# A change to a kernel

A Trainium2 kernel in Tile for eight cores. Each change is traced through the code before it is run; then its result is given, and at the end why.

## The inputs

From the reference program:

~~~python
D_MODEL = 2048
BATCH = 1
SEQ = 256
DEPTH = 2
N_MIXERS = 2
EPS = 1e-6
DA_HEADS = 8
DA_HEAD_DIM = 128
DA_V_DIM = 2 * DA_HEAD_DIM
DA_QK_WIDTH = DA_HEADS * 2 * DA_HEAD_DIM
DA_V_WIDTH = DA_HEADS * DA_V_DIM
ROPE_THETA = 500000.0
ROPE_DIM = DA_HEAD_DIM // 4
Q_BLOCK = 128
SSM_D_INNER = 2 * D_MODEL
SSM_HEAD_DIM = 64
SSM_HEADS = SSM_D_INNER // SSM_HEAD_DIM
SSM_GROUPS = 8
SSM_HPG = SSM_HEADS // SSM_GROUPS
SSM_D_STATE = 128
SSM_CONV = 4
SSM_CHUNK = 128
SSM_CONV_DIM = SSM_D_INNER + 2 * SSM_GROUPS * SSM_D_STATE
SSM_IN_DIM = SSM_D_INNER + SSM_CONV_DIM + SSM_HEADS
D_FF = 4 * D_MODEL
N_ATTN_LAYERS = (DEPTH + 1) // 2
N_SSM_LAYERS = DEPTH // 2
kernel_name = "hybrid_diffattn_mamba2_sqrelu"
_drawn_inputs = setup_float32
def setup_float32(seed: int = 0) -> dict:
    key = jax.random.key(0)
    ks = jax.random.split(key, 20)
    f32 = jnp.float32
    nrm = lambda k, shape, scale: jax.random.normal(k, shape, f32) * scale
    dt0 = jnp.exp(jax.random.uniform(ks[11], (N_SSM_LAYERS, SSM_HEADS), f32, math.log(1e-3), math.log(1e-1)))
    return {
        "x": nrm(ks[0], (BATCH, SEQ, D_MODEL), 1.0),
        "mixer_norm": 1.0 + nrm(ks[1], (DEPTH, D_MODEL), 0.02),
        "mlp_norm": 1.0 + nrm(ks[2], (DEPTH, D_MODEL), 0.02),
        "attn_w_qkv": nrm(ks[3], (N_ATTN_LAYERS, D_MODEL, 2 * DA_QK_WIDTH + DA_V_WIDTH), D_MODEL ** -0.5),
        "attn_q_norm": 1.0 + nrm(ks[4], (N_ATTN_LAYERS, DA_HEAD_DIM), 0.02),
        "attn_k_norm": 1.0 + nrm(ks[5], (N_ATTN_LAYERS, DA_HEAD_DIM), 0.02),
        "attn_lambda": nrm(ks[6], (N_ATTN_LAYERS, 4, DA_HEAD_DIM), 0.1),
        "attn_subln": 1.0 + nrm(ks[7], (N_ATTN_LAYERS, DA_V_DIM), 0.02),
        "attn_w_o": nrm(ks[8], (N_ATTN_LAYERS, DA_V_WIDTH, D_MODEL), DA_V_WIDTH ** -0.5),
        "ssm_w_in": nrm(ks[9], (N_SSM_LAYERS, D_MODEL, SSM_IN_DIM), D_MODEL ** -0.5),
        "ssm_conv_w": nrm(ks[10], (N_SSM_LAYERS, SSM_CONV, SSM_CONV_DIM), SSM_CONV ** -0.5),
        "ssm_conv_b": nrm(ks[12], (N_SSM_LAYERS, SSM_CONV_DIM), 0.02),
        "ssm_dt_bias": dt0 + jnp.log(-jnp.expm1(-dt0)),
        "ssm_a_log": jnp.log(jax.random.uniform(ks[13], (N_SSM_LAYERS, SSM_HEADS), f32, 1.0, 16.0)),
        "ssm_d": 1.0 + nrm(ks[14], (N_SSM_LAYERS, SSM_HEADS), 0.02),
        "ssm_norm": 1.0 + nrm(ks[15], (N_SSM_LAYERS, SSM_D_INNER), 0.02),
        "ssm_w_out": nrm(ks[16], (N_SSM_LAYERS, SSM_D_INNER, D_MODEL), SSM_D_INNER ** -0.5),
        "mlp_w1": nrm(ks[17], (DEPTH, D_MODEL, D_FF), D_MODEL ** -0.5),
        "mlp_w2": nrm(ks[18], (DEPTH, D_FF, D_MODEL), D_FF ** -0.5),
    }
def setup_float32(seed=0):
    import zlib
    import numpy as np
    out = dict(_drawn_inputs(seed))
    spreads = {}
    factors = {'attn_q_norm': 3.415,
     'attn_k_norm': 3.028,
     'attn_subln': 3.479,
     'ssm_conv_b': 4.205,
     'ssm_d': 8.0,
     'ssm_norm': 5.602}
    for name, (base, spread) in spreads.items():
        noise = np.random.default_rng([zlib.crc32(name.encode()), seed]).standard_normal(out[name].shape)
        drawn = base * np.exp(spread * noise) if base else spread * noise
        out[name] = __import__('jax').numpy.asarray(drawn.astype(out[name].dtype))
    for name, factor in factors.items():
        out[name] = (out[name] * factor).astype(out[name].dtype)
    return out
def setup_inputs():
    return {k: jnp.asarray(v).astype(jnp.bfloat16) for k, v in setup_float32(0).items()}
~~~

## The kernel

This version passes the check below. Parts that the changes do not touch are left out, as marked.

~~~python
import math
import ml_dtypes
import numpy as np
import concourse.bass as bass
from concourse import mybir
ALL = ("core_a", "core_b", "hbm")
BF = mybir.dt.bfloat16
F32 = mybir.dt.float32
F32R = mybir.dt.float32r
ACT = mybir.ActivationFunctionType
ALU = mybir.AluOpType
GROUPS = [list(range(8))]
EPS = 1e-6
NEG = -1.0e30
LAM0 = 0.8 - 0.6 * math.exp(0.0)
def input_shard_spec():
    return {
        "attn_w_o": (None, ALL, None),
        "ssm_w_out": (None, ALL, None),
        "mlp_w1": (None, None, ALL),
        "ssm_norm": (None, ALL),
        "ssm_dt_bias": (None, ALL),
        "ssm_a_log": (None, ALL),
        "ssm_d": (None, ALL),
    }
# ... lines 26 to 38 left out
def kernel(tc, ins, outs):
# ... lines 40 to 52 left out
    ):
        def mm_tile(shape=(128, 512), dt=F32):
            return pmm.tile(list(shape), dt, name="mm")
        def fill_tile(shape=(128, 512), dt=F32):
            return pfill.tile(list(shape), dt, name="fl")
        clock = [0.0]
        pending = []
        def tick(ns):
            clock[0] += ns
            while True:
                due = [e for e in pending if e[0] <= clock[0]]
                if not due:
                    return
                e = min(due, key=lambda e: e[0])
                pending.remove(e)
                e[1]()
        def later(ns, fn):
            e = [clock[0] + ns, fn]
            pending.append(e)
            return e
        def force(e):
            if e in pending:
                pending.remove(e)
                e[1]()
        def co(ns, gen):
            def step():
                w = next(gen, None)
                if w is not None:
                    later(w, step)
            later(ns, step)
        def settle():
            while pending:
                e = min(pending, key=lambda e: e[0])
                pending.remove(e)
                e[1]()
        def drive(gen):
            for ns in gen:
                tick(ns)
        def take(gen, ns):
            while ns > 0:
                w = next(gen, None)
                if w is None:
                    return
                ns -= w
                tick(w)
        def chain(*gens):
            for g in gens:
                yield from g() if callable(g) else g
        def aux_tile(shape=(128, 512), dt=F32):
            return paux.tile(list(shape), dt, name="aux")
        cb = cp.tile([128, cb_np.shape[1]], BF, name="cb")
        ident, mask_qk, tri, gt = [cb[:, 128 * j:128 * j + 128] for j in range(4)]
        sel = cb[:, 512:528]
        fills = cp.tile([128, 2, 128], BF, name="fills")
        inv_d, ones = fills[:, 0], fills[:, 1]
        x_d = ins["x"][0]
        xt = [ap_.tile([128, 2048], BF, name=f"xt{h}", tag="g") for h in range(2)]
        def load_x(h, engs):
            n = 2048 // len(engs)
            for j, eng in enumerate(engs):
                eng.dma_start(out=xt[h][:, n * j:n * j + n], in_=x_d[128 * h:128 * h + 128, n * j:n * j + n])
        vrows = cp.tile([32, 128], BF, name="vrows")
        nc.scalar.dma_start(out=vrows[:], in_=ins["mixer_norm"].rearrange("l (c p) -> (l c) p", p=128))
        nc.scalar.dma_start(out=cb[:, 0:128], in_=cb_d[:, 0:128])
        brow = ap_.tile([1, 6, 128], BF, name="brow", tag="send")
# ... lines 118 to 125 left out
        def wload(out, in_, paced=3):
            d = nc.sync.dma_start(out=out, in_=in_)
            if paced and len(wloads) >= paced:
                tc.add_manual_dep(d.ins, wloads[-paced].ins.name, sync_info, reason="pace")
            wloads.append(d)
            return d
        def kp(ap):
            return ap.rearrange("(k p) f -> p k f", p=128)
        wqk = wp.tile([128, 16, 512], BF, name="wqk", tag="wz")
        wv = wp.tile([128, 16, 256], BF, name="wv", tag="wv")
        wq_d = kp(ins["attn_w_qkv"][0])
        for k0, k1, j in ((0, 4, 1), (0, 4, 0), (4, 8, 1), (4, 8, 0), (8, 12, 1), (8, 12, 0), (12, 16, 1), (12, 14, 0), (14, 16, 0)):
            ks = slice(k0, k1)
            wload(wqk[:, ks, 256 * j:256 * j + 256], wq_d[:, ks, bass.ds(pid * 256 + 2048 * j, 256)], paced=0)
        csf = cp.tile([128, 2, 64], F32, name="csf")
        nc.sync.dma_start(out=csf[:], in_=cs_d[:, :].rearrange("p (h c) -> p h c", h=2))
# ... lines 142 to 147 left out
        wo = wp.tile([128, 2, 2048], BF, name="wo", tag="wo")
# ... lines 149 to 153 left out
        vrowsm = ap_.tile([32, 128], BF, name="vrowsm", tag="cbT", bufs=1)
        nc.gpsimd.dma_start(out=vrowsm[:], in_=ins["mlp_norm"].rearrange("l (c p) -> (l c) p", p=128))
        vrows2 = cp.tile([36, 128], BF, name="vrows2")
# ... lines 157 to 163 left out
            nc.gpsimd.dma_start(out=vrows2[r:r + rows, :], in_=src)
        for t in range(4):
            nc.gpsimd.dma_start(out=vrows2[14 + 4 * t:18 + 4 * t, :], in_=cw[t, bass.ds(gpid * 512, 512)].rearrange("(c p) -> c p", p=128))
        cbd = ins["ssm_conv_b"]
        nc.gpsimd.dma_start(out=vrows2[30:34, :], in_=cbd[0, bass.ds(gpid * 512, 512)].rearrange("(c p) -> c p", p=128))
        nc.gpsimd.dma_start(out=vrows2[34:35, :], in_=cbd[:, bass.ds(gpid * 128 + 4096, 128)])
        nc.gpsimd.dma_start(out=vrows2[35:36, :], in_=cbd[:, bass.ds(gpid * 128 + 5120, 128)])
        vidx.update({"subln": 64, "snorm": 66, "cwB": 70, "cwC": 74, "cw": 78, "cbias": 94})
        x_own_t = wp.tile([16, 2, 2048], BF, name="xown", tag="wxs")
        x_own = [x_own_t[:, h] for h in range(2)]
        for h in range(2):
            nc.gpsimd.dma_start(out=x_own[h], in_=x_d[bass.ds(gpid * 16 + 128 * h, 16), :])
        xg = wp.tile([128, 16, 256], BF, name="xg", tag="wbc")
        w1 = [None, None]
        w2 = [None, None]
        def load_mlp(l, paced):
            w1[l] = wp.tile([128, 16, 1024], BF, name="w1")
            w2[l] = wp.tile([128, 8, 2048], BF, name="w2")
            d1, d2 = kp(ins["mlp_w1"][l]), kp(ins["mlp_w2"][l])
            for f in range(4):
                for kg in range(4):
                    ks = slice(4 * kg, 4 * kg + 4)
                    yield wload(w1[l][:, ks, 256 * f:256 * f + 256], d1[:, ks, 256 * f:256 * f + 256], paced)
            for j in range(4):
                for k in range(0, 8, 2):
                    yield wload(w2[l][:, k:k + 2, 512 * j:512 * j + 512], d2[:, bass.ds(pid * 8 + k, 2), 512 * j:512 * j + 512], paced)
        mlp0 = load_mlp(0, 4)
        def load_mlp0(n, gate=None):
            for i in range(n):
                d = next(mlp0, None)
                if i < 4 and gate is not None and d is not None:
                    tc.add_manual_dep(d.ins, gate.ins.name, sync_info, reason="gate")
        load_mlp0(4)
        eps_t = cp.tile([128, 1], F32, name="eps_t")
        warm = cp.tile([128, 128], BF, name="warm")
        nc.vector.memset(warm[:], 0.0)
        wps = aux_tile()
        for _ in range(6):
            nc.tensor.matmul(wps[:], lhsT=warm[:], rhs=warm[:].unsqueeze(1).broadcast_to([128, 4, 128]), start=True, stop=True)
        nc.vector.memset(eps_t[:], EPS)
        nc.vector.memset(ones, 1.0)
        nc.vector.memset(inv_d, 1.0 / 2048)
        xbc = cp.tile([128, 6, 259], BF, name="xbc")
        nc.vector.memset(xbc[:, :, 0:3], 0.0)
        identf = cp.tile([128, 128], F32R, name="identf")
        nc.vector.tensor_copy(identf[:], ident)
        vec = cp.tile([128, 128], F32, name="vec")
        vps = aux_tile((128, 32), BF)
        nc.tensor.transpose(vps[:], vrows[:], ident[:32, :32])
        nc.vector.tensor_copy(vec[:, 0:32], vps[:])
        def vcol(key, c=0):
            return vec[:, vidx[key] + c:vidx[key] + c + 1]
        def rsqrt_act(out, in_, scale):
            nc.scalar.activation(out, in_, ACT.Ln, bias=eps_t[:out.shape[0]], scale=scale)
            nc.scalar.activation(out, out, ACT.Exp, scale=-0.5)
        rx = [None, None]
        rx2 = [None, None]
        ssx = [cp.tile([128, 8], F32, name=f"ssx{h}") for h in range(2)]
        def x_prep(h, j):
            junk = ap_.tile([128, 1024], BF, name="junk", tag="recv")
            nc.scalar.activation(junk[:], xt[h][:, 1024 * j:1024 * j + 1024], ACT.Square, accum_out=ssx[h][:, j:j + 1])
        lrx = [None, None]
        def x_prep2(h):
            rx[h], lrx[h] = ssx[h][:, 2:3], ssx[h][:, 3:4]
            nc.vector.tensor_tensor(rx[h], ssx[h][:, 0:1], ssx[h][:, 1:2], ALU.add)
            nc.scalar.activation(lrx[h], rx[h], ACT.Ln, bias=eps_t[:], scale=1.0 / 2048)
            nc.scalar.activation(rx[h], lrx[h], ACT.Exp, scale=-0.5)
        def x_prep3(h):
            rx2[h] = ssx[h][:, 4:5]
            nc.vector.tensor_scalar(rx2[h], rx[h], rx[h], 1.0 / 128, ALU.mult, ALU.mult)
            nc.vector.tensor_scalar_mul(lrx[h], lrx[h], -0.5)
        def x_transpose(h, g, tp):
            for j in range(4):
                c = 4 * g + j
                nc.tensor.transpose(tp[:, j], xt[h][:, 128 * c:128 * c + 128], ident)
        def x_gain(h, g, tp):
            gain = vec[:, vidx[("mix", 0)] + 4 * g:vidx[("mix", 0)] + 4 * g + 4]
            nc.vector.tensor_tensor(xg[:, 4 * g:4 * g + 4, 128 * h:128 * h + 128], tp[:], gain.unsqueeze(2).broadcast_to([128, 4, 128]), ALU.mult)
        for g in range(4):
            tp = (mm_tile if g % 2 else aux_tile)((128, 4, 128), BF)
            x_transpose(0, g, tp)
            x_gain(0, g, tp)
        x_prep(0, 0)
        x_prep(0, 1)
        x_prep2(0)
        x_prep3(0)
        ps_qk, ps_v = [None, None], [None, None]
        gqk = cp.tile([128, 2, 128], F32, name="gqk")
        bcv = ap_.tile([128, 4, 128], BF, name="bcv", tag="send")
        for i, (c0, n) in enumerate(((0, 2), (2, 4))):
            bps = aux_tile((128, n, 128))
            nc.tensor.matmul(bps[:], lhsT=ones[0:1], rhs=brow[:, c0:c0 + n], start=True, stop=True)
            if i == 0:
                nc.vector.tensor_scalar_mul(gqk[:, 0], bps[:, 0], 128 ** -0.5)
                nc.vector.tensor_copy(gqk[:, 1], bps[:, 1])
            else:
                nc.vector.tensor_copy(bcv[:], bps[:])
        def qk_a():
            pq, pk = fill_tile((128, 256)), fill_tile((128, 256))
            ps_qk[0] = (pq[:], pk[:])
            for kg in range(4):
                for ps, j in ((pk, 1), (pq, 0)):
                    for k in range(4 * kg, 4 * kg + 4):
                        nc.tensor.matmul(ps[:], lhsT=xg[:, k, 0:128], rhs=wqk[:, k, 256 * j:256 * j + 256], start=k == 0, stop=k == 15)
        def qk_gen(h):
            ps = fill_tile()
            ps_qk[h] = (ps[:, 0:256], ps[:, 256:512])
            for k in range(16):
                nc.tensor.matmul(ps[:], lhsT=xg[:, k, 128 * h:128 * h + 128], rhs=wqk[:, k], start=k == 0, stop=k == 15)
                yield 263
        vtile = fill_tile()
        def v_gen(h):
            ps_v[h] = vtile[:, 256 * h:256 * h + 256]
            for k in range(16):
                nc.tensor.matmul(ps_v[h], lhsT=xg[:, k, 128 * h:128 * h + 128], rhs=wv[:, k], start=k == 0, stop=k == 15)
                yield 131
        qk_a()
        vA = v_gen(0)
        def v_a(n):
            for _ in range(n):
                next(vA, None)
        lsum = cp.tile([128, 2], F32, name="lsum")
        lexp = cp.tile([128, 2], F32, name="lexp")
        nlam = cp.tile([128, 1], F32, name="nlam")
        def lam_a():
            ljunk = ap_.tile([128, 128], F32, name="ljunk", tag="t1", bufs=1)
            for c in range(2):
                nc.vector.scalar_tensor_tensor(ljunk[:], bcv[:, 2 * c], 1.0, bcv[:, 2 * c + 1], ALU.mult, ALU.mult, accum_out=lsum[:, c:c + 1])
            nc.scalar.activation(lexp[:], lsum[:], ACT.Exp)
        def lam_b():
            nc.vector.tensor_tensor(nlam[:], lexp[:, 1:2], lexp[:, 0:1], ALU.subtract)
            nc.vector.tensor_scalar_add(nlam[:], nlam[:], -LAM0)
        sgain = cp.tile([128, 2], F32, name="sgain")
        h_own = [None, None]
        def vec_rest():
            vp = aux_tile((128, 68), BF)
            nc.tensor.transpose(vp[:, 0:32], vrowsm[:], ident[:32, :32])
            nc.tensor.transpose(vp[:, 32:68], vrows2[:], ident[:36, :36])
            return vp
        def vec_rest2(vp):
            nc.vector.tensor_copy(vec[:, 32:100], vp[:])
            nc.vector.tensor_scalar_mul(sgain[:], vec[:, vidx["subln"]:vidx["subln"] + 2], 1.0 - LAM0)
        def own_residual(h):
            tp = aux_tile((128, 16, 16), BF)
            for c in range(16):
                nc.tensor.transpose(tp[:, c], x_own[h][:, 128 * c:128 * c + 128], ident[:16, :16])
            h_own[h] = ap_.tile([128, 16, 16], F32, name=f"hown{h}", bufs=2)
            nc.vector.tensor_copy(h_own[h][:], tp[:])
        kT = cp.tile([128, 2, 256], F32R, name="kT")
        vt = cp.tile([128, 2, 256], BF, name="vt")
        def attn_pre(h):
            ssq = ap_.tile([128, 4], F32, name="ssq")
            sj = ap_.tile([128, 2, 128], F32, name="sj", tag="xw", bufs=1)
            r4 = ap_.tile([128, 4], F32, name="r4")
            qn = ap_.tile([128, 4, 128], F32R, name="qn", tag="b2", bufs=4)
            for j in (1, 0):
                ps, cs = ps_qk[h][j], slice(2 * j, 2 * j + 2)
                def mult():
                    nc.vector.tensor_tensor(qn[:, 2 * j:2 * j + 2], ps.rearrange("p (c b) -> p c b", c=2), gqk[:, j:j + 1].broadcast_to([128, 2, 128]), ALU.mult)
                mult()
                for c in range(2):
                    nc.scalar.activation(sj[:, c], ps[:, 128 * c:128 * c + 128], ACT.Square, accum_out=ssq[:, 2 * j + c:2 * j + c + 1])
                nc.scalar.activation(r4[:, cs], ssq[:, cs], ACT.Ln, bias=eps_t[:], scale=rx2[h])
                nc.scalar.activation(r4[:, cs], r4[:, cs], ACT.Exp, scale=-0.5, bias=lrx[h])
            t1 = ap_.tile([128, 4, 32], F32, name="t1", bufs=1)
            t2 = ap_.tile([128, 4, 32], F32, name="t2", bufs=1)
            cosb = csf[:, h, 0:32].unsqueeze(1).broadcast_to([128, 4, 32])
            nsin = csf[:, h, 32:48].unsqueeze(1).broadcast_to([128, 4, 16])
            psin = csf[:, h, 48:64].unsqueeze(1).broadcast_to([128, 4, 16])
            nc.vector.tensor_tensor(t2[:, :, 0:16], qn[:, :, 16:32], nsin, ALU.mult)
            nc.vector.tensor_tensor(t2[:, :, 16:32], qn[:, :, 0:16], psin, ALU.mult)
            nc.vector.tensor_tensor(t1[:], qn[:, :, 0:32], cosb, ALU.mult)
            nc.vector.tensor_tensor(qn[:, :, 0:32], t1[:], t2[:], ALU.add)
            for c in range(2, 4):
                nc.vector.tensor_scalar_mul(qn[:, c], qn[:, c], r4[:, c:c + 1])
            return qn, r4
        def attn_v(h):
            nc.scalar.activation(vt[:, h], ps_v[h], ACT.Copy, scale=rx[h])
        def nop():
            pass
        def attn_core(h, qr, r4, hooks, res, **out_kw):
            hook = lambda name: hooks.get(name, nop)()
            yield 0
            nk = h + 1
            tq, tk = aux_tile((128, 2, 128), F32R), aux_tile((128, 2, 128), F32R)
            for c in range(2):
                nc.tensor.transpose(tq[:, c], qr[:, c], identf[:])
            for c in range(2):
                nc.tensor.transpose(tk[:, c], qr[:, 2 + c], identf[:])
            qT = ap_.tile([128, 2, 128], F32R, name="qT", bufs=1)
            nc.vector.tensor_copy(qT[:], tq[:])
            nc.scalar.copy(kT[:, :, 128 * h:128 * h + 128], tk[:])
            hook("pre_scores")
            sc = mm_tile()
            scv = sc[:].rearrange("p (c k) -> p c k", c=2)
            for c in range(2):
                nc.tensor.matmul(scv[:, c, 0:128 * nk], lhsT=qT[:, c], rhs=kT[:, c, 0:128 * nk], start=True, stop=False, skip_group_check=True)
                nc.tensor.matmul(scv[:, c, 128 * h:128 * h + 128], lhsT=ident, rhs=mask_qk, start=False, stop=True, skip_group_check=True)
            hook("post_scores")
            nmax = ap_.tile([128, 2], F32, name="nmax")
            nc.vector.reduce_max(nmax[:], scv[:, :, 0:128 * nk], axis=mybir.AxisListType.X, negate=True)
            nc.vector.tensor_tensor(nmax[:], nmax[:], r4[:, 0:2], ALU.mult)
            pe = ap_.tile([128, 2, 256], F32, name="pexp", tag="b2", bufs=4)
            psm = ap_.tile([128, 2], F32, name="psm")
            for c in range(2):
                nc.scalar.activation(pe[:, c, 0:128 * nk], scv[:, c, 0:128 * nk], ACT.Exp, bias=nmax[:, c:c + 1], scale=r4[:, c:c + 1], accum_out=psm[:, c:c + 1])
            hook("exp")
            rs = ap_.tile([128, 2], F32, name="rs")
            nc.vector.reciprocal(rs[:], psm[:])
            lr0 = ap_.tile([128, 1], F32, name="lr0")
            nc.scalar.activation(lr0[:], rs[:, 0:1], ACT.Ln)
            hook("post_sum")
            rho = ap_.tile([128, 1], F32, name="rho")
            nc.vector.tensor_scalar(rho[:], psm[:, 0:1], rs[:, 1:2], nlam[:], ALU.mult, ALU.mult)
            am = ap_.tile([128, 256], BF, name="am", bufs=1)
            nc.vector.scalar_tensor_tensor(am[:, 0:128 * nk], pe[:, 1, 0:128 * nk], rho[:], pe[:, 0, 0:128 * nk], ALU.mult, ALU.add)
            r02 = ap_.tile([128, 1], F32, name="r02")
            hook("pre_aT")
            tp2 = aux_tile((128, 2, 128), BF)
            for j in range(nk):
                nc.tensor.transpose(tp2[:, j], am[:, 128 * j:128 * j + 128], ident)
            aT = ap_.tile([128, 2, 128], BF, name="aT", bufs=1)
            nc.vector.tensor_copy(aT[:, 0:nk], tp2[:, 0:nk])
            nc.vector.tensor_scalar(r02[:], rs[:, 0:1], rs[:, 0:1], 1.0 / 256, ALU.mult, ALU.mult)
            hook("pre_o")
            op = [aux_tile((128, 128)) for _ in range(2)]
            for v in range(2):
                for j in range(nk):
                    nc.tensor.matmul(op[v][:], lhsT=vt[:, j, 128 * v:128 * v + 128], rhs=aT[:, j], start=j == 0, stop=j == nk - 1)
            oT = ap_.tile([128, 2, 128], BF, name="oT")
            osq = ap_.tile([128, 2, 128], BF, name="osq", bufs=1)
            nc.vector.tensor_scalar_mul(oT[:, 0], op[0][:], sgain[:, 0:1])
            nc.scalar.activation(oT[:, 1], op[1][:], ACT.Copy, scale=sgain[:, 1:2])
            for v in range(2):
                nc.scalar.activation(osq[:, v], op[v][:], ACT.Square)
            hook("pre_out")
            def rr_fn():
                sp = aux_tile((128, 1))
                for v in range(2):
                    nc.tensor.matmul(sp[:], lhsT=osq[:, v], rhs=ones[:, 0:1], start=v == 0, stop=v == 1)
                rr = ap_.tile([128, 1], F32, name="rr")
                nc.scalar.activation(rr[:], sp[:], ACT.Ln, bias=eps_t[:], scale=r02[:])
                nc.scalar.activation(rr[:], rr[:], ACT.Exp, scale=-0.5, bias=lr0[:])
                return rr[:]
            yield from tok_out(res, [oT[:, k] for k in range(2)], lambda k: wo[:, k], rr_fn, **out_kw)
        def tok_out(res, lts, wv_, scale_fn=None, tile4=mm_tile, tile=mm_tile, after=None):
            send = ap_.tile([128, 2048], BF, name="send")
            n = len(lts)
            scale = None
            for j in range(4):
                ps = tile() if j < 3 else tile4()
                for k in range(n):
                    nc.tensor.matmul(ps[:], lhsT=lts[k], rhs=wv_(k)[:, 512 * j:512 * j + 512], start=k == 0, stop=k == n - 1)
                    yield 263
                if j == 0 and scale_fn is not None:
                    scale = scale_fn()
                dst = send[:, 512 * j:512 * j + 512]
                if j % 2 == 0:
                    i = nc.scalar.activation(dst, ps[:], ACT.Copy, scale=scale if scale is not None else 1.0)
                elif scale is not None:
                    i = nc.vector.tensor_scalar_mul(dst, ps[:], scale)
                else:
                    i = nc.vector.tensor_copy(dst, ps[:])
                if after is not None:
                    after(j, send, i)
            res["send"] = send
        class Exchange:
            def __init__(self, h, out_name="g", out_shape=(128, 8, 256), tag="g", extra=(), sems=2):
                self.h = h
                self.recv = ap_.tile([128, 2048], BF, name="recv")
                self.g = ap_.tile(list(out_shape), BF, name=out_name, tag=tag)
                self.cm = tc.collective(replica_groups=GROUPS, shared_outs=[self.recv[:], self.g[:], *extra], sems=sems, stream=f"s{h}")
                self.cc = self.cm.__enter__()
            def a2a_piece(self, i, send):
                cs = slice(1024 * i, 1024 * i + 1024)
                s = self.cc.sems[(0, 2)[i]]
                local = self.cc.sems[3] if i == 0 else None
                inc = self.cc.remote_dma_broadcast_einops(self.recv[:, cs], send[:, cs], remote_sem=s, rearrange="R (S t) d -> S (R t) d", local_sem=local)
                if i == 1:
                    self.cc.wait_inc(self.cc.sems[3], nc.gpsimd.remote_dma_broadcast_local_sem_inc, acquire_for_writing=[send[:, 0:1024]], block_collective=True)
                    self.cc.wait_inc(self.cc.sems[0], inc, acquire=[self.recv[:, 0:1024]])
                    self.cc.wait_inc(s, inc, acquire=[self.recv[:, cs]])
            def a2a(self, send):
                s = self.cc.sems[0]
                inc = self.cc.remote_dma_broadcast_einops(self.recv[:], send[:], remote_sem=s, rearrange="R (S t) d -> S (R t) d")
                self.cc.wait_inc(s, inc, acquire=[self.recv[:]])
                return self.recv
            def ag(self, own, repeat, close=True):
                s = self.cc.sems[1]
                inc = self.cc.remote_dma_broadcast_einops(self.g[:], own, remote_sem=s, repeat=repeat)
                self.cc.wait_inc(s, inc, acquire=[self.g[:]])
                if close:
                    self.cm.__exit__(None, None, None)
            def ag_norm(self, hb):
                self.ag(hb[:].rearrange("p c t -> p (c t)"), "R p c -> S p R c")
                return self.g[:].rearrange("p r (c t) -> p c r t", c=16)
        selr = [sel, sel]
        gates = []
        def own_sum(h, recv, square=True, halves=1, each=None):
            hn_own = ap_.tile([128, 16, 16], F32, name=f"hown{h}", bufs=2)
# ... lines 464 to 475 left out
            sq = ap_.tile([128, 16, 16], BF, name="sq", bufs=1)
            nc.scalar.activation(sq[:], hn_own[:], ACT.Square)
            return hn_own, sq
        def mean_sq(sq):
            pm = aux_tile((128, 256))
            nc.tensor.matmul(pm[:], lhsT=inv_d, rhs=sq[:].rearrange("p c t -> p (c t)"), start=True, stop=True)
            ms = ap_.tile([128, 16], F32, name="ms", bufs=1)
            nc.vector.reduce_sum(ms[:], pm[:].rearrange("p (c t) -> p t c", c=16), axis=mybir.AxisListType.X)
            return ms
        def gain3(gkey):
            return vec[:, vidx[gkey]:vidx[gkey] + 16].unsqueeze(2).broadcast_to([128, 16, 16])
        def gather_mix(ex, gkey, res, wait=1500, sq_dve=False):
            h = ex.h
            hn_own, sq = own_sum(h, ex.recv, not sq_dve)
            if sq_dve:
                sq = ap_.tile([128, 16, 16], BF, name="sq", bufs=1)
                nc.vector.tensor_tensor(sq[:], hn_own[:], hn_own[:], ALU.mult)
            hg = ap_.tile([128, 16, 16], F32, name="hg", bufs=1)
# ... lines 494 to 496 left out
            rstd = ap_.tile([128, 16], F32, name="rstd")
            rsqrt_act(rstd[:], ms[:], 1.0)
            yield 600
            hb = ap_.tile([128, 16, 16], BF, name="hb", bufs=1)
# ... lines 501 to 503 left out
        def gather_mlp(ex, gkey, res, wait=1100, halves=1, mid=None):
            h = ex.h
            hb = ap_.tile([128, 16, 16], BF, name="hb", bufs=1)
            def each(x, cs):
                nc.vector.tensor_tensor(hb[:, cs], x[:, cs], gain3(gkey)[:, cs], ALU.mult)
                if mid is not None and cs.start == 0:
                    mid()
# ... lines 511 to 514 left out
            r2 = ap_.tile([128, 16], F32, name="rstd")
            nc.vector.tensor_scalar_add(r2[:], ms[:], EPS)
            nc.vector.reciprocal(r2[:], r2[:])
            sr = ap_.tile([128, 16], BF, name=f"selr{h}")
            nc.vector.tensor_tensor(sr[:], r2[:], sel, ALU.mult)
            selr[h] = sr[:]
        def mlp_up(l, g, res):
            hT = []
            for i, (f0, n) in enumerate(((0, 4), (4, 2), (6, 2))):
                ps = mm_tile((128, 128 * n))
                for f in range(n):
                    fc = f0 + f
                    for k in range(16):
                        nc.tensor.matmul(ps[:, 128 * f:128 * f + 128], lhsT=w1[l][:, k, 128 * fc:128 * fc + 128], rhs=g[:, k], start=k == 0, stop=k == 15)
                        yield 66
                rl = ap_.tile([128, 128 * n], BF, name="rl", bufs=1)
                nc.scalar.activation(rl[:], ps[:], ACT.Relu)
                ht = ap_.tile([128, n, 128], BF, name=f"hT{i}", bufs=2)
                nc.vector.tensor_tensor(ht[:].rearrange("p a b -> p (a b)"), rl[:], rl[:], ALU.mult)
                hT += [ht[:, f] for f in range(n)]
            res["hT"] = hT
        def mlp_down(l, res, tile=mm_tile):
            yield from tok_out(res, res["hT"], lambda k: w2[l][:, k], None, tile, tile=tile)
        qkB = qk_gen(1)
        def qk_b(n):
            for _ in range(n):
                next(qkB, None)
        tpx = {}
        def xb(g):
            tpx[g] = mm_tile((128, 4, 128), BF)
            x_transpose(1, g, tpx[g])
        def xe(g):
            x_gain(1, g, tpx[g])
        qrA, r4A = attn_pre(0)
        xb(0)
        xb(1)
        def a_pre_scores():
            vp.append(vec_rest())
            v_a(8)
            lam_a()
            xe(0)
            xe(1)
        vp = []
        def a_post_scores():
            xb(2)
            xb(3)
            qk_b(4)
            v_a(8)
        def a_exp():
            lam_b()
            xe(2)
            xe(3)
            attn_v(0)
            qk_b(2)
        def a_post_sum():
            x_prep(1, 0)
        def a_pre_aT():
            vec_rest2(vp[0])
        def a_pre_o():
            qk_b(2)
        def a_pre_out():
            qk_b(2)
        exA = Exchange(0, sems=4)
        rA, rB = {}, {}
        def a_after(j, send, i):
            if j % 2:
                exA.a2a_piece(j // 2, send)
            if j == 3:
                load_mlp0(2, i)
        drive(attn_core(0, qrA, r4A, {"pre_scores": a_pre_scores, "post_scores": a_post_scores, "exp": a_exp, "post_sum": a_post_sum, "pre_aT": a_pre_aT, "pre_o": a_pre_o, "pre_out": a_pre_out}, rA, tile4=fill_tile, after=a_after))
        own_residual(0)
        x_prep(1, 1)
        qk_b(4)
        gatA = gather_mlp(exA, ("mlp", 0), rA, halves=2, mid=lambda: qk_b(2))
        next(gatA)
        load_mlp0(32, gates[1])
        x_prep2(1)
        x_prep3(1)
        own_residual(1)
        qk_b(16)
        qrB, r4B = attn_pre(1)
        vB = v_gen(1)
        drive(vB)
        attn_v(1)
        upA = mlp_up(0, rA["g"], rA)
        wz = wp.tile([128, 16, 512], BF, name="wz", tag="wz")
        wxs = wp.tile([128, 16, 512], BF, name="wxs")
        wbc = wp.tile([128, 16, 256], BF, name="wbc", tag="wbc")
        wdt = wp.tile([128, 16, 8], BF, name="wdt")
        wi_d = kp(ins["ssm_w_in"][0])
        ssmv = cp.tile([128, 3, 8], BF, name="ssmv")
        for j, key in enumerate(("ssm_dt_bias", "ssm_a_log", "ssm_d")):
            nc.sync.dma_start(out=ssmv[:, j], in_=ins[key][0].partition_broadcast(128))
        wload(wdt[:], wi_d[:, :, bass.ds(pid * 8 + 10240, 8)])
        for kg in range(2):
            ks = slice(8 * kg, 8 * kg + 8)
            wload(wbc[:, ks, 0:128], wi_d[:, ks, bass.ds(pid * 128 + 8192, 128)])
            wload(wbc[:, ks, 128:256], wi_d[:, ks, bass.ds(pid * 128 + 9216, 128)])
        for wt, base in ((wxs, 4096), (wz, 0)):
            for kg in range(8):
                ks = slice(2 * kg, 2 * kg + 2)
                wload(wt[:, ks], wi_d[:, ks, bass.ds(pid * 512 + base, 512)])
        wout = [wp.tile([128, 2, 2048], BF, name=f"wout{j}", tag="wo" if j == 0 else "wo1") for j in range(2)]
        wout_d = kp(ins["ssm_w_out"][0])
        for k in range(4):
            for j in range(2):
                wload(wout[k // 2][:, k % 2, 1024 * j:1024 * j + 1024], wout_d[:, k, 1024 * j:1024 * j + 1024])
        for _ in load_mlp(1, 4):
            pass
        exB = Exchange(1, sems=4)
        take(upA, 1500)
        drive(attn_core(1, qrB, r4B, {"pre_scores": lambda: take(upA, 700), "exp": lambda: (take(upA, 1300), drive(gatA), take(upA, 2000)), "pre_aT": lambda: take(upA, 800), "pre_o": lambda: take(upA, 700), "pre_out": lambda: take(upA, 900)}, rB, tile=fill_tile, after=lambda j, send, i: exB.a2a_piece(j // 2, send) if j % 2 else None))
        aexp = cp.tile([128, 8], F32, name="aexp")
        nc.scalar.activation(aexp[:], ssmv[:, 1], ACT.Exp)
        dch = cp.tile([128, 4], F32, name="dch")
        dv = ssmv[:, 2].rearrange("p (c two) -> p two c", two=2)
        nc.vector.tensor_copy(dch[0:64], dv[0:64, 0])
        nc.vector.tensor_copy(dch[64:128], dv[64:128, 1])
        diag = wp.tile([128, 28, 128], BF, name="diag", tag="wv")
        def diag_gen():
            for c in range(6):
                for t in range(4):
                    col = vcol("cw", 4 * t + c) if c < 4 else vcol("cwB" if c == 4 else "cwC", t)
                    nc.vector.tensor_scalar_mul(diag[:, 4 * c + t], ident, col)
                yield 700
            for c in range(4):
                nc.vector.tensor_scalar_mul(diag[:, 24 + c], ident, dch[:, c:c + 1])
        drive(upA)
        downA = mlp_down(0, rA, fill_tile)
        co(3300, gather_mlp(exB, ("mlp", 0), rB, halves=2))
        take(downA, 25 * 263)
        settle()
        upB = mlp_up(0, rB["g"], rB)
        take(upB, 4290)
        drive(downA)
        exA = Exchange(0)
        exA.a2a(rA["send"])
        xA, xB = {}, {}
        co(300, diag_gen())
        co(5000, gather_mix(exA, ("mix", 1), xA))
        drive(upB)
        drive(mlp_down(0, rB))
        settle()
        exB = Exchange(1)
        exB.a2a(rB["send"])
        def fm_gen(ps, wt, g, cs):
            for j, c in enumerate(cs):
                for k in range(16):
                    nc.tensor.matmul(ps[:, 128 * j:128 * j + 128], lhsT=wt[:, k, 128 * c:128 * c + 128], rhs=g[:, k], start=k == 0, stop=k == 15)
                    yield 66
        def silu_in(w, ps, cs):
            if cs is None:
                nc.vector.tensor_scalar_max(w[:], ps, -40.0)
            else:
                for j, c in enumerate(cs):
                    nc.vector.tensor_scalar(w[:, 128 * j:128 * j + 128], ps[:, 128 * j:128 * j + 128], vcol("cbias", c), -40.0, ALU.add, ALU.max)
        def sigmoid(e, w):
            nc.scalar.activation(e[:], w[:], ACT.Exp, scale=-1.0)
            nc.scalar.activation(e[:], e[:], ACT.Ln, bias=1.0)
            nc.scalar.activation(e[:], e[:], ACT.Exp, scale=-1.0)
        def silu(ps, cs, name, bufs=2, wait=1500):
            w = ap_.tile([128, 256], F32, name="sw", bufs=2)
            silu_in(w, ps, cs)
            e = ap_.tile([128, 256], F32, name="se", bufs=2)
            sigmoid(e, w)
            o = ap_.tile([128, 2, 128], BF, name=name, bufs=bufs)
            def last():
                nc.vector.tensor_tensor(o[:].rearrange("p a b -> p (a b)"), w[:], e[:], ALU.mult)
            return o, later(wait, last)
        def conv(h, cs):
            ps = mm_tile()
            for j, c in enumerate(cs):
                dst = ps[:, 128 * j:128 * j + 128]
                for t in range(4):
                    nc.tensor.matmul(dst, lhsT=diag[:, 4 * c + t], rhs=xbc[:, c, t + 128 * h:t + 128 * h + 128], start=t == 0, stop=t == 3)
            return ps[:, 0:256]
        def xcols(c, h):
            return xbc[:, c:c + 2, 3 + 128 * h:131 + 128 * h]
        def ssm_in(h, g, res):
            gc = ap_.tile([128, 16, 128], BF, name="gc", tag="recv")
            nc.vector.tensor_copy(gc[:].rearrange("p c (r t) -> p c r t", r=8), g)
            pbc = fill_tile()
            yield from fm_gen(pbc, wbc, g, (0, 1))
            nc.scalar.copy(xcols(4, h), pbc[:, 0:256].rearrange("p (c t) -> p c t", c=2))
            pd = aux_tile((128, 8))
            for k in range(16):
                nc.tensor.matmul(pd[:], lhsT=gc[:, k], rhs=wdt[:, k], start=k == 0, stop=k == 15)
                yield 25
            u = ap_.tile([128, 8], F32, name="dtu")
            nc.vector.tensor_tensor(u[:], pd[:], ssmv[:, 0], ALU.add)
            na_ = ap_.tile([128, 8], F32, name="dtna")
            nc.scalar.activation(na_[:], u[:], ACT.Abs)
            nc.scalar.activation(na_[:], na_[:], ACT.Exp, scale=-1.0)
            nc.scalar.activation(na_[:], na_[:], ACT.Ln, bias=1.0)
            dt = ap_.tile([128, 8], F32, name="dt")
            dtA = ap_.tile([128, 8], BF, name="dtA")
            dw = ap_.tile([128, 8, 128], BF, name="dw", tag="b2", bufs=4)
            def dt_last():
                nc.vector.scalar_tensor_tensor(dt[:], u[:], 0.0, na_[:], ALU.max, ALU.add)
                nc.vector.scalar_tensor_tensor(dtA[:], dt[:], -1.0, aexp[:], ALU.mult, ALU.mult)
                for j in range(2):
                    hs = slice(4 * j, 4 * j + 4)
                    nc.vector.tensor_tensor(dw[:, hs], gt.unsqueeze(1).broadcast_to([128, 4, 128]), dtA[:, hs].unsqueeze(2).broadcast_to([128, 4, 128]), ALU.mult)
            dtl = later(900, dt_last)
            res["dt"] = dt
            px = fill_tile()
            yield from fm_gen(px, wxs, g, (0, 1))
            nc.vector.tensor_copy(xcols(0, h), px[:, 0:256].rearrange("p (c t) -> p c t", c=2))
            force(dtl)
            pa = aux_tile((128, 8))
            nc.tensor.matmul(pa[:], lhsT=gt if h == 0 else tri, rhs=dtA[:], start=True, stop=True)
            key = "de" if h == 0 else "ea"
            res[key] = ap_.tile([128, 8], F32, name=key)
            nc.scalar.activation(res[key][:], pa[:], ACT.Exp)
            res["b"], bl = silu(conv(h, (4, 5)), (4, 5), "bcT")
            yield 660
            bT, cT = res["b"][:, 0], res["b"][:, 1]
            dec = ap_.tile([128, 8, 128], BF, name="dec", tag="b2", bufs=4)
            mT = ap_.tile([128, 8, 128], BF, name="mT", tag="b2", bufs=4)
            pbs = []
            for g2 in range(2):
                pb = (mm_tile, fill_tile)[g2]()
                pbs.append(pb)
                for j in range(4):
# ... lines 739 to 741 left out
            def dec_fn(g2):
                nc.scalar.activation(dec[:, 4 * g2:4 * g2 + 4].rearrange("p a b -> p (a b)"), pbs[g2][:], ACT.Exp)
# ... lines 744 to 746 left out
            dec_fn(1)
            px2 = fill_tile()
            xs2 = fm_gen(px2, wxs, g, (2, 3))
            for _ in range(24):
# ... lines 751 to 755 left out
            cbT = ap_.tile([128, 128], BF, name="cbT", bufs=1)
# ... lines 757 to 760 left out
            def m_fn():
                for g2 in range(2):
                    nc.vector.tensor_tensor(mT[:, 4 * g2:4 * g2 + 4], dec[:, 4 * g2:4 * g2 + 4], cbT[:].unsqueeze(1).broadcast_to([128, 4, 128]), ALU.mult)
            res["m"] = m_fn
            res["mT"] = mT
        def ssm_z(h, g, res, i):
            pz = fill_tile()
            yield from fm_gen(pz, wz, g, (2 * i, 2 * i + 1))
            w = ap_.tile([128, 256], F32, name=f"zw{i}", bufs=1)
            silu_in(w, pz[:, 0:256], None)
            e = ap_.tile([128, 256], F32, name=f"ze{i}", bufs=1)
            sigmoid(e, w)
            res[f"z{i}"] = (w, e, clock[0] + 1600)
        state = [None]
        def ssm_core(h, res, done):
            dt, mT = res["dt"], res["mT"]
            bT, cT = res["b"][:, 0], res["b"][:, 1]
            xdt = ap_.tile([128, 8, 64], BF, name="xdt", bufs=1)
            xw = ap_.tile([128, 8, 64], BF, name="xw", bufs=1) if h == 0 else None
# ... lines 780 to 783 left out
            def xdt_half(i):
                xtp = aux_tile((128, 2, 128), BF)
                for c in range(2):
                    nc.tensor.transpose(xtp[:, c], xs[i][:, c], ident)
                d = dt[:, 4 * i:4 * i + 4].unsqueeze(2).broadcast_to([128, 4, 64])
                nc.vector.tensor_tensor(xdt[:, 4 * i:4 * i + 4], xtp[:].rearrange("p c (b q) -> p (c b) q", b=2), d, ALU.mult)
                if h == 0:
                    de = res["de"][:, 4 * i:4 * i + 4].unsqueeze(2).broadcast_to([128, 4, 64])
                    nc.vector.tensor_tensor(xw[:, 4 * i:4 * i + 4], xdt[:, 4 * i:4 * i + 4], de, ALU.mult)
# ... lines 793 to 796 left out
            if h == 0:
                btp = mm_tile((128, 128), BF)
                nc.tensor.transpose(btp[:], bT, ident)
                res["bt"] = ap_.tile([128, 128], BF, name="bt", bufs=1)
                nc.scalar.copy(res["bt"][:], btp[:])
            yo = None
            if h == 1:
                pyo = mm_tile()
                nc.tensor.matmul(pyo[:], lhsT=cT, rhs=state[0][:], start=True, stop=True)
                yo = ap_.tile([128, 8, 64], BF, name="yo", bufs=1)
# ... lines 807 to 819 left out
            if h == 0:
                pst = mm_tile()
                nc.tensor.matmul(pst[:], lhsT=res["bt"][:], rhs=xw[:].rearrange("p a b -> p (a b)"), start=True, stop=True)
                st = ap_.tile([128, 512], BF, name="st", bufs=1)
# ... lines 824 to 827 left out
            ysq = ap_.tile([128, 4, 128], BF, name="ysq", bufs=1)
            yg = []
            as3 = lambda t: t[:].rearrange("p (c t) -> p c t", c=2)
            for i in range(2):
                while f"z{i}" not in res:
# ... lines 833 to 835 left out
                t = ap_.tile([128, 2, 128], F32, name=f"tg{i}", bufs=1)
                nc.vector.tensor_tensor(t[:], as3(w), gn[:, 2 * i:2 * i + 2].unsqueeze(2).broadcast_to([128, 2, 128]), ALU.mult)
                yield max(0, when - clock[0])
                y = ap_.tile([128, 2, 128], BF, name=f"yg{i}", bufs=1)
# ... lines 840 to 845 left out
        def ssm_out(done, out, tile=mm_tile):
            yg, ysq = done["y"]
            def rg_fn():
                pss = aux_tile((128, 1))
                for c in range(4):
                    nc.tensor.matmul(pss[:], lhsT=ysq[:, c], rhs=ones[:, 0:1], start=c == 0, stop=c == 3)
                rg = ap_.tile([128, 1], F32, name="rg")
                rsqrt_act(rg[:], pss[:], 1.0 / 512)
                return rg[:]
            yield from tok_out(out, [yg[c // 2][:, c % 2] for c in range(4)], lambda k: wout[k // 2][:, k % 2], rg_fn, tile, tile=tile)
        gA = xA["g"]
        inA, inB, yA, yB = {}, {}, {}, {}
        co(6300, gather_mix(exB, ("mix", 1), xB, 3700, True))
        drive(ssm_in(0, gA, inA))
        while "g" not in xB:
            settle()
        gB = xB["g"]
        rA, rB = {}, {}
        exA = Exchange(0)
        zA = chain(ssm_z(0, gA, inA, 0), ssm_z(0, gA, inA, 1))
        take(zA, 600)
        co(0, ssm_core(0, inA, yA))
        drive(zA)
        siB = ssm_in(1, gB, inB)
        while "y" not in yA:
            take(siB, 66)
        drive(ssm_out(yA, rA))
        exA.a2a(rA["send"])
        co(4300, gather_mlp(exA, ("mlp", 1), rA, 1900))
        drive(siB)
        zB = chain(ssm_z(1, gB, inB, 0), ssm_z(1, gB, inB, 1))
        take(zB, 1100)
        co(0, ssm_core(1, inB, yB))
        drive(zB)
        w2c = [wp.tile([128, 32, 256], BF, name=f"w2c{j}", tag=("wxs", "wz")[j]) for j in range(2)]
        w2c_d = kp(ins["mlp_w2"][1])
        for kk in range(0, 64, 4):
            wload(w2c[kk // 32][:, kk % 32:kk % 32 + 4], w2c_d[:, kk:kk + 4, bass.ds(pid * 256, 256)], 4)
        while "g" not in rA:
            tick(100)
        upA = mlp_up(1, rA["g"], rA)
        while "y" not in yB:
            take(upA, 66)
        drive(ssm_out(yB, rB, fill_tile))
        drive(upA)
        settle()
        exB = Exchange(1)
        exB.a2a(rB["send"])
        co(1000, gather_mix(exB, ("mlp", 1), rB))
        drive(mlp_down(1, rA))
        settle()
        def store(h, full, cs):
            nc.sync.dma_start(out=outs[0][0, 128 * h:128 * h + 128, cs], in_=full[:, cs])
        def finish_a():
            own_sum(0, exA.recv, square=False)
            hb = ap_.tile([128, 16, 16], BF, name="hb", bufs=1)
            nc.vector.tensor_copy(hb[:], h_own[0][:])
            yield 1000
            fo = ap_.tile([16, 2048], BF, name="fo", tag="send")
            for j in range(2):
                tp = fill_tile((16, 8, 128), BF)
                for c in range(8):
                    nc.tensor.transpose(tp[:, c], hb[:, 8 * j + c], ident)
                (nc.vector.tensor_copy if j else nc.scalar.copy)(fo[:, 1024 * j:1024 * j + 1024], tp[:].rearrange("p a b -> p (a b)"))
            yield 2800
            exA.ag(fo[:], "R t d -> S (R t) d", close=False)
            store(0, exA.g, slice(0, 2048))
        hTg2 = [wp.tile([128, 2, 8, 256], BF, name=f"hTg{j}", tag=("wo", "wo1")[j]) for j in range(2)]
        hTg = [hTg2[i // 2][:, i % 2] for i in range(4)]
        fin = wp.tile([128, 1280], BF, name="fin", tag="wv")
        resr = fin[:, 0:256].rearrange("p (r f) -> p r f", r=8)
        full = wp.tile([128, 2, 8, 256], BF, name="fullb", tag="wbc")
        parts = ((0, 80), (80, 48))
        fulls = [full[0:n, i] for i, (_, n) in enumerate(parts)]
        exA = Exchange(0, "full", (128, 2048), extra=[t[:] for t in hTg2] + [resr, full[:]], sems=9)
        exA.a2a(rA["send"])
        def bcast(i, out, in_, **pattern):
            cc, sem = exA.cc, exA.cc.sems[2 + i]
            inc = cc.remote_dma_broadcast_einops(out, in_, remote_sem=sem, **pattern)
            cc.wait_inc(sem, inc, acquire=[out])
# ... lines 926 to 928 left out
        co(5600, finish_a())
        gB = rB["g"]
        for i in range(4):
            ps = mm_tile((128, 256))
# ... lines 933 to 937 left out
            rl = ap_.tile([128, 256], BF, name="rls", tag="rl", bufs=1)
            nc.scalar.activation(rl[:], ps[:], ACT.Relu)
            hs = ap_.tile([128, 256], BF, name=f"hs{i}", tag=("hT1", "hT2", "ysq", "xdt")[i], bufs=(2, 2, 1, 1)[i])
            nc.vector.tensor_tensor(hs[:], rl[:], rl[:], ALU.mult)
            bcast(i, hTg[i], hs[:], repeat="R p f -> S p R f")
        settle()
        pso = [fill_tile((128, 2, n)) for _, n in parts]
        def down_b(part, i):
            t0, n = parts[part]
            for r in range(8):
                for f in range(2):
                    kk = 8 * r + 2 * i + f
                    for c in range(2):
                        nc.tensor.matmul(pso[part][:, c], lhsT=w2c[kk // 32][:, kk % 32, 128 * c:128 * c + 128], rhs=hTg[i][:, r, 128 * f + t0:128 * f + t0 + n], start=i == 0 and r == 0 and f == 0 and c == 0, stop=i == 3 and r == 7 and f == 1, skip_group_check=True)
                        tick(n * 0.52)
        finals = []
        def finish_b(part):
            t0, n = parts[part]
            rs_ = slice(t0 // 16, (t0 + n) // 16)
            fd = fin[:, 512 + 2 * t0:512 + 2 * t0 + 2 * n].rearrange("p (c t) -> p c t", c=2)
            nc.vector.tensor_tensor(fd.rearrange("p c (r t) -> p c r t", t=16), pso[part][:].rearrange("p c (r t) -> p c r t", t=16), resr[:, rs_].rearrange("p r (c t) -> p c r t", c=2), ALU.add)
            yield 500
            tp = aux_tile((n, 256), BF)
            for c in range(2):
                nc.tensor.transpose(tp[:, 128 * c:128 * c + 128], fd[:, c], ident)
            fo = fin[0:n, 768 + 256 * part:1024 + 256 * part]
            finals.append(nc.vector.tensor_copy(fo, tp[:]))
            bcast(5 + part, fulls[part], fo, repeat="R p f -> S p R f")
# ... lines 966 to 973 left out
        settle()
        drive(finish_b(1))
        exA.cm.__exit__(None, None, None)
        for (t0, n), f in zip(parts, fulls):
            d = nc.sync.dma_start(out=outs[0][0, 128 + t0:128 + t0 + n, :], in_=f.rearrange("p r c -> p (r c)"))
            if t0 == 0:
                tc.add_manual_dep(d.ins, finals[1].ins.name, sync_info, reason="after the last piece")
~~~

## The check

Each version is built for the chip and then run in the instruction-level simulator with its race detector on. The run must end, and the outputs must be finite and agree with the reference within bounds. A version can fail by a data race, a semaphore race, a deadlock, NaN or inf, wrong values, a read of memory that it has not written, or a refusal by the build. The simulator fills memory that was never written with NaN and refuses most reads of bytes that still belong to an earlier tile. Tile gives a tile its slot at its first write; tiles of one tag take their slots in the order in which the code first writes them, while other ready work may be reordered; a deadlock over slots is found when the kernel is built.

## Change 1, to the kernel above

~~~diff
--- before.py
+++ after.py
@@ -266,10 +266,11 @@
                     for k in range(4 * kg, 4 * kg + 4):
                         nc.tensor.matmul(ps[:], lhsT=xg[:, k, 0:128], rhs=wqk[:, k, 256 * j:256 * j + 256], start=k == 0, stop=k == 15)
         def qk_gen(h):
-            ps = fill_tile()
-            ps_qk[h] = (ps[:, 0:256], ps[:, 256:512])
+            pq, pk = fill_tile((128, 256)), fill_tile((128, 256))
+            ps_qk[h] = (pq[:], pk[:])
             for k in range(16):
-                nc.tensor.matmul(ps[:], lhsT=xg[:, k, 128 * h:128 * h + 128], rhs=wqk[:, k], start=k == 0, stop=k == 15)
+                for j, ps in ((1, pk), (0, pq)):
+                    nc.tensor.matmul(ps[:], lhsT=xg[:, k, 128 * h:128 * h + 128], rhs=wqk[:, k, 256 * j:256 * j + 256], start=k == 0, stop=k == 15)
                 yield 263
         vtile = fill_tile()
         def v_gen(h):
@@ -623,7 +624,7 @@
             pass
         exB = Exchange(1, sems=4)
         take(upA, 1500)
-        drive(attn_core(1, qrB, r4B, {"pre_scores": lambda: take(upA, 700), "exp": lambda: (take(upA, 1300), drive(gatA), take(upA, 2000)), "pre_aT": lambda: take(upA, 800), "pre_o": lambda: take(upA, 700), "pre_out": lambda: take(upA, 900)}, rB, tile=fill_tile, after=lambda j, send, i: exB.a2a_piece(j // 2, send) if j % 2 else None))
+        drive(attn_core(1, qrB, r4B, {"pre_scores": lambda: take(upA, 400), "exp": lambda: (take(upA, 1300), drive(gatA), take(upA, 1700)), "pre_aT": lambda: take(upA, 800), "pre_o": lambda: take(upA, 700), "pre_out": lambda: take(upA, 900)}, rB, tile=fill_tile, after=lambda j, send, i: exB.a2a_piece(j // 2, send) if j % 2 else None))
         aexp = cp.tile([128, 8], F32, name="aexp")
         nc.scalar.activation(aexp[:], ssmv[:, 1], ACT.Exp)
         dch = cp.tile([128, 4], F32, name="dch")
~~~

### Trace

1. Hunks, in order.
 - Hunk 1, `qk_gen`: one `fill_tile()` becomes `pq` and `pk`, each (128, 256) F32. Each of 16 steps issues two 256-column matmuls. This touches the "fl" tag, `ps_qk[1]`, and reads of `xg` and `wqk`.
 - Hunk 2, second `attn_core`: `take(upA, 700)` becomes 400 and `take(upA, 2000)` becomes 1700. This moves matmuls of `mlp_up` and the first writes of its "mm" tiles.

2. Do the new operands hold the right columns? The load fills `wqk[:, ks, 256 * j:256 * j + 256]` from offset `pid * 256 + 2048 * j`, so j=0 is q and j=1 is k. At k=0, `pk` gets columns 256:512 and `pq` gets 0:256. The same holds at k=7 and k=15. `ps_qk[h] = (pq[:], pk[:])` keeps q at 0 and k at 1, as `attn_pre` indexes with `ps_qk[h][j]`. Each [128, 256] F32 output is 1 KiB, within one bank.

3. Could the interleaved groups clear each other's bits? The Trainium skill's PSUM page says a first matmul clears written bits over the whole 2 KiB bank in the quadrants it writes. `pk` and `pq` are separate tiles, each padded to a bank. At k=0 each has `start=k == 0` on its own bank; steps 1 to 14 add, and 15 stops. No group meets another's clear.

4. Are all 16 steps written before the reads? The calls before `attn_pre(1)` are `qk_b(4)`, 2, 2, 2, 4, the `mid` 2 and `qk_b(16)`. The last exhausts the generator wherever `mid` falls. `ps_qk[1]` is set on the first `next`, in `a_post_scores`. `mult()` reads 256 columns as (2, 128), and the two Squares read 128 each, all written.

5. Does the extra "fl" tile close a cycle of slots? The pool's depth is in left-out lines. First writes run: A's `pk`, `pq`, `vtile` (`v_a(8)` in `a_pre_scores`), B's `pk`, B's `pq`, then j=3 of A's `tok_out` through `tile4=fill_tile`. A's `pk` and `pq` are released by `attn_pre(0)`.
 - With three slots, `vtile` and B's two fill the pool, and the j=3 tile is held until `attn_pre(1)` has read one. Do those reads need j=3?

6. Following that chain: B's 32 matmuls need `xg` columns 128:256, made by `xe(0)` to `xe(3)`, and `wqk`, loaded early. The readers are `mult()` (needs `gqk` and a "b2" slot) and the Squares (write `sj` and `ssq`). "b2" has four slots, with A's `qn` and `pexp` ahead of B's `qn`. `sj` has one slot, freed by A's Ln and Squares long before.
 - `rx2[1]` and `lrx[1]` enter only in later Ln and Exp, after the PSUM reads. Nothing here reads A's `send`, `recv` or the gate `i` that `load_mlp0(2, i)` uses. Other ready work may be placed ahead of the held j=3 write, so the wait ends.

7. With two slots, `vtile` and B's `pk` hold both, and B's `pq` waits. `pk` takes its own sixteen matmuls without `pq`, and `attn_pre` visits `for j in (1, 0)`, so `pk` is read and released first. `pq` follows, then j=3 after a further release. `vtile` needs `vB` and `attn_v(1)`, neither depending on j=3. This chain also has an end.

8. Hunk 2 by count: a step is 66 ns. The takes were 23, 11, 20, 31, 13, 11, 14, sum 123 of 128. They become 23, 7, 20, 26, 13, 11, 14, sum 114. Running sums are now 23, 30, 50, 76, 89, 100, 114.
 - The "mm" tiles change at matmuls 64 and 96. The first tile precedes `sc`; the second still starts in the second half of "exp" (76, formerly 85); the third starts in "pre_o" (100) instead of "pre_aT" (98).

9. Does the move reorder "mm" writes? The order stays first tile, `sc`, second, third, then j=3 of B's `tok_out`, whose `tile4` defaults to `mm_tile`. `sc` is last read by the Exp before the "exp" hook. The remaining 14 matmuls come from `drive(upA)`, before `mlp_down(0, rA, fill_tile)` reads `rA["hT"]`. No read comes before its writer.

10. Does the changed clock fire a callback elsewhere? `co` and `later` are first used after this `drive`, so `pending` is empty here. `drive(gatA)` keeps its place after the 1300 take.

11. Left out in part: `_consts`, `gather_mix`, `gather_mlp`, `own_sum`, `ssm_core`, `ssm_in`, and the pool depths. The riskiest new access is the j=3 fill tile held behind B's pair; it is closed by `for j in (1, 0):` in `attn_pre(1)`, whose PSUM reads need nothing from j=3. Values and bank groups agree, so the forecast is a pass, with some doubt over slot scheduling.

Verdict before the run: it passes the check (chance of passing: 77 in 100).

### Result

The version deadlocked.

~~~text
concourse.bass_interp.DeadlockException: Deadlock detected!
Tile fl_458 (needed by I-459, InstMatmult from kernel.py::417) is waiting for a slot of tag 'fl' (without tag= or offset=, a tile's tag is its name) of pool 'pfill' (bufs=3); all of that tag's slots are held by fl_249, fl_368, fl_369.
If the tiles on a line above must be live at the same time, raise bufs= for their tag or give some of them another tag.
Core 0, ins I-460, InstMatmult from kernel.py::417 deadlocked waiting for instruction I-459, InstMatmult from kernel.py::417 to start in instruction I-460
Core 0, ins I-461, InstTensorScalarPtr from kernel.py::425 deadlocked waiting for instruction I-460, InstMatmult from kernel.py::417 to complete in instruction I-461
Core 0, ins I-462, InstRemoteDMABroadcastHostgenTriggerAnt from kernel.py::442 deadlocked waiting for instruction I-461, InstTensorScalarPtr from kernel.py::425 to complete in instruction I-462
Core 0, ins I-463, InstRemoteWaitInc from kernel.py::444 deadlocked waiting for instruction I-462, InstRemoteDMABroadcastHostgenTriggerAnt from kernel.py::442 to start in instruction I-463
Core 0, ins I-464, InstRemoteWaitInc from kernel.py::445 deadlocked waiting for instruction I-463, InstRemoteWaitInc from kernel.py::444 to start in instruction I-464
Core 0, ins I-465, InstRemoteWaitInc from kernel.py::446 deadlocked waiting for instruction I-462, InstRemoteDMABroadcastHostgenTriggerAnt from kernel.py::442 to complete in instruction I-465
Core 0, ins I-465, InstRemoteWaitInc from kernel.py::446 deadlocked waiting for instruction I-464, InstRemoteWaitInc from kernel.py::445 to start in instruction I-465
Core 0, ins I-466, InstDMACopy from kernel.py::127 deadlocked waiting for instruction I-461, InstTensorScalarPtr from kernel.py::425 to complete in instruction I-466
Core 0, ins I-467, InstDMACopy from kernel.py::127 deadlocked waiting for instruction I-461, InstTensorScalarPtr from kernel.py::425 to complete in instruction I-467
[cut]
~~~

## Trying a fix

Tag `fl` has three slots, held by fl_249, fl_368 and fl_369: by first-write order `vtile` and B's new pair. Fl_458 is the j=3 tile of A's `tok_out`, from `tile4=fill_tile`; I-459 and I-460 are its two matmuls, and evacuation I-461, send I-462 and the gated copies I-466 and I-467 wait behind them. B's PSUM reads are in `attn_pre(1)`, and six of the sixteen `qk_gen` steps are also written after j=3; `vtile` lasts until `attn_v(1)`. Steps 5 and 6 trusted reordering to bring a release forward; the build did not, and what holds those reads back lies in the cut part. The second `fill_tile` of `qk_gen` set it off. The repair must free j=3 from B's pair. Its `mm` tag needs only tiles written and read earlier, and keeps the split.

~~~diff
--- before.py
+++ after.py
@@ -583,5 +583,5 @@
             if j == 3:
                 load_mlp0(2, i)
-        drive(attn_core(0, qrA, r4A, {"pre_scores": a_pre_scores, "post_scores": a_post_scores, "exp": a_exp, "post_sum": a_post_sum, "pre_aT": a_pre_aT, "pre_o": a_pre_o, "pre_out": a_pre_out}, rA, tile4=fill_tile, after=a_after))
+        drive(attn_core(0, qrA, r4A, {"pre_scores": a_pre_scores, "post_scores": a_post_scores, "exp": a_exp, "post_sum": a_post_sum, "pre_aT": a_pre_aT, "pre_o": a_pre_o, "pre_out": a_pre_out}, rA, after=a_after))
         own_residual(0)
         x_prep(1, 1)
~~~

The j=3 tile now takes an `mm` slot, whose earlier users, `tpx`, `sc` and j=0 to 2 among them, are all read without it. The `fl` tag then carries `vtile` and B's pair, exactly three, and its next tile is B's own output after `attn_pre(1)` and `attn_v(1)`. PSUM space is unchanged. The risk is a second wait hidden behind the first, or a changed schedule in the first exchange; both look small. Chance of passing: 88 in 100.

The patched version passed the check.

The run confirms that A's j=3 tile in the `fl` tag was the one piece too many: with it in `mm`, B's separate `pq` and `pk` and the shorter `take` calls pass together. The patched version was not run on a chip. The patch cures the fault for the check. It gives up only j=3's place in `pfill`, so that piece now takes its turn behind the `mm` tiles. `tile4=aux_tile` is another place, untried. No run shows what held B's reads back, and the printed lines do not show that it lies in the cut part, as the text before the patch says.

## Why change 1 failed

The rule comes from the message and from how Tile gives slots: when all slots of a tag are held, a tile's first write waits until an earlier tile of that tag is released. Before the change the single 512-column `ps` protected these lines: `vtile`, `ps` and j=3 filled the three slots exactly, so j=3 needed no release from B's half.

On a chip. The build stops while the instructions are being ordered, so no program exists and nothing reaches a chip.

The trace in hindsight. Step 6 went wrong: "Other ready work may be placed ahead of the held j=3 write, so the wait ends." It made a promise that the remaining `qk_b` steps and `attn_pre(1)` would overtake. Step 5 had the right question and the right holders at three slots, but neither step counted what was still unwritten at j=3. Step 4 lists the calls, and the hooks put 10 of the 16 steps before j=3; the rest stand after the `drive` of `attn_core`. Step 7 leaned on the same assumption for two slots, a depth the kernel does not have. Step 11 carried it into the verdict. Step 6 also has a slip without effect: `sj` is touched only by the Squares, and the Ln reads `ssq`. Its sentence that `rx2[1]` and `lrx[1]` enter after the PSUM reads holds only within each half: the k half's Ln and Exp are written before the q half's `mult()` and Squares. Steps 2 to 4 and the counts in step 8 hold on a recount: 123 and 114 matmuls. The order of "mm" writes in step 9 held for the change; the patched version adds A's j=3 ahead of it, and passes.

To carry over. When a change adds a live tile to a tag, for example by splitting one tile into two, count the tiles live in code order at each later first write of that tag. If they fill all the slots, every release is written after that first write, and `tc.manual_schedule` fixes the order of the engines concerned, do not rely on the scheduler to pull the releasing work ahead.
